# A modulated layer of convolution, gated linear attention and gated feed-forward

A Trainium2 kernel in Tile, and a series of changes to it. Each change is traced through the code, then its result is given.

`drive` walks a list of units. Each unit loads a weight block by DMA into a `raw` tile. Except in the `plain` units, which multiply the raw block itself, ScalarE copies it to an F32R high part, VectorE subtracts to get the low part, and TensorE accumulates three products per block. The sums stand in `psp` banks, of which there are eight. Other work is hung on the units' `early`, `pre`, `mid` and `late` lists: the modulation sums of `mod_steps`, the level-by-level attention scores of `gla_level`, the convolution and the norms. Most activations share the `big` slots, and the long modulation sums share two `macc` slots. Tracked reads and writes order the engines, and a tile's slot is reused only after its last reader.

## The inputs

The reference program's inputs, by name, type and shape:

~~~text
x: float32 [1, 256, 2048]
c: float32 [1, 2048]
w_mod: float32 [1, 2048, 12288]
b_mod: float32 [1, 12288]
mix_pre_w: float32 [1, 2048]
mix_post_w: float32 [1, 2048]
w_in: float32 [1, 2048, 6160]
conv_w: float32 [1, 3, 1024]
gate_w2: float32 [1, 16, 512]
gate_b: float32 [1, 512]
gla_norm_w: float32 [1, 256]
w_out: float32 [1, 2048, 2048]
ffn_pre_w: float32 [1, 2048]
ffn_post_w: float32 [1, 2048]
w_up: float32 [1, 2048, 11264]
ffn_conv_w: float32 [1, 3, 11264]
w_down: float32 [1, 5632, 2048]
~~~

## The kernel

This version passes the check below.

~~~python
from contextlib import ExitStack
import concourse.bass as bass
from concourse import mybir
from concourse._compat import with_exitstack
F32 = mybir.dt.float32
F32R = mybir.dt.float32r
BF16 = mybir.dt.bfloat16
U8 = mybir.dt.uint8
AF = mybir.ActivationFunctionType
ALU = mybir.AluOpType
AX = mybir.AxisListType
P = 128
D = 2048
T = 256
KT = D // P
DFF = 5632
EPS = 1e-6
NMIX = 48
HEADS = 4
TAU = 16.0
QS = 128.0 ** -0.5
CHUNKS = (2, 4, 5, 5)
NMASK = 6
NBIG = 26
GEND = -3
FULL = (6, 10, 14)
NRAW = 4
NHI = 3
NLO = 2
NHF = 3
class Unit:
    def __init__(self, prep, low, mm, fin=()):
        self.prep, self.low, self.mm, self.fin = prep, low, mm, fin
        self.early, self.pre, self.mid, self.late = [], [], [], []
def spread(steps, units):
    places = [p for u in units for p in (u.early, u.mid)]
    for i, f in enumerate(steps):
        places[i * len(places) // len(steps)].append(f)
def drive(units):
    due = {}
    n = len(units)
    units[0].prep()
    units[0].low()
    units[1].prep()
    for i, u in enumerate(units):
        for f in u.early:
            f()
        if i + 2 < n:
            units[i + 2].prep()
        if i + 1 < n:
            units[i + 1].low()
        for f in u.pre:
            f()
        u.mm()
        for f in u.mid:
            f()
        for f in due.pop(i, ()):
            f()
        for f in u.late:
            f()
        for lag, f in enumerate(u.fin):
            due.setdefault(i + 1 + lag, []).append(f)
    for i in sorted(due):
        for f in due[i]:
            f()
@with_exitstack
def layer_kernel(ctx: ExitStack, tc, x, c, w_mod, b_mod, mix_pre_w, mix_post_w, w_in, conv_w, gate_w2, gate_b,
                 gla_norm_w, w_out, ffn_pre_w, ffn_post_w, w_up, ffn_conv_w, w_down, ident_in, masks_in, out):
    nc = tc.nc
    x, out = x[0], out[0]
    w_mod, w_in, w_out, w_up, w_down = w_mod[0], w_in[0], w_out[0], w_up[0], w_down[0]
    const = ctx.enter_context(tc.tile_pool(name="const", bufs=1))
    small = ctx.enter_context(tc.tile_pool(name="small", bufs=1))
    big = ctx.enter_context(tc.tile_pool(name="big", bufs=NBIG))
    wts = ctx.enter_context(tc.tile_pool(name="wts", bufs=2))
    psp = ctx.enter_context(tc.tile_pool(name="psp", bufs=8, space=bass.MemoryType.PSUM))
    uid = [0]
    def nm(s):
        uid[0] += 1
        return f"{s}_{uid[0]}"
    def slot(shape, dt=F32):
        return big.tile(shape, dt, tag="big", name=nm("big"))
    def bank(shape):
        return psp.tile(shape, F32, tag="ps", name=nm("ps"))
    def col(n, name, dt=F32):
        return const.tile([P, n], dt, tag=name, name=name)
    def raw_tile(shape):
        return wts.tile(shape, F32, tag="raw", name=nm("raw"), bufs=NRAW)
    def stt(o, a, s, b, op0=ALU.mult, op1=ALU.add):
        nc.vector.scalar_tensor_tensor(o, a, s, b, op0=op0, op1=op1)
    def high(raw, shape):
        hi = wts.tile(shape, F32R, tag="wh", name=nm("wh"), bufs=NHI)
        nc.scalar.copy(hi, raw)
        return hi
    def low(raw, hi, shape):
        lo = wts.tile(shape, F32R, tag="wl", name=nm("wl"), bufs=NLO)
        nc.vector.tensor_sub(lo, raw, hi.bitcast(F32))
        return lo
    c_sb = col(KT, "c_sb")
    nc.scalar.dma_start(c_sb, c.rearrange("b (p j) -> p (b j)", j=KT))
    c_act = col(KT, "c_act")
    nc.scalar.activation(c_act, c_sb, AF.Silu)
    ident = col(P, "ident")
    nc.scalar.dma_start(ident, ident_in)
    ones = col(P, "ones")
    nc.gpsimd.memset(ones, 1.0)
    eps_t = col(1, "eps_t")
    nc.gpsimd.memset(eps_t, EPS)
    xs = [[slot([P, 1024]) for _ in range(2)] for _ in range(2)]
    NSV = 58
    sv_r = const.tile([NSV, P], F32, tag="sv_r", name="sv_r")
    sv = col(NSV, "sv")
    def small_columns():
        ps = bank([P, NSV])
        nc.tensor.transpose(ps, sv_r, ident[:NSV, :NSV])
        nc.vector.tensor_copy(sv, ps)
    pre_c, fpre_c = sv[:, 0:16], sv[:, 16:32]
    def conv_c(k, o):
        return sv[:, 32 + k * 8 + o:33 + k * 8 + o]
    fcw = const.tile([P, 3, 88], F32, tag="fcw", name="fcw")
    def load_fcw():
        fr = slot([88, 3, P])
        nc.gpsimd.dma_start(fr, ffn_conv_w.rearrange("l k (o p) -> (l o) k p", p=P))
        ps = bank([P, 3, 88])
        for k in range(3):
            nc.tensor.transpose(ps[:, k, :], fr[:, k, :], ident[:88, :88])
        nc.scalar.copy(fcw, ps)
    gla = {}
    alr_w = const.tile([P, KT, 16], F32, tag="alr_w", name="alr_w")
    def load_small():
        nc.gpsimd.dma_start(sv_r[0:16, :], mix_pre_w.rearrange("l (o p) -> (l o) p", p=P))
        nc.gpsimd.dma_start(sv_r[16:32, :], ffn_pre_w.rearrange("l (o p) -> (l o) p", p=P))
        nc.gpsimd.dma_start(sv_r[32:56, :], conv_w.rearrange("l k (o p) -> (l k o) p", p=P))
        nc.gpsimd.dma_start(sv_r[56:58, :], gla_norm_w.rearrange("l (o p) -> (l o) p", p=P))
        nc.gpsimd.dma_start(alr_w, w_in[:, 6144:6160].rearrange("(k p) n -> p k n", p=P))
    def load_gate():
        gw = gla["w"] = slot([17, 512])
        nc.gpsimd.dma_start(gw[0:16, :], gate_w2[0])
        nc.gpsimd.dma_start(gw[16:17, :], gate_b)
    def load_x(t):
        for h in range(2):
            nc.sync.dma_start(xs[t][h], x[t * P:(t + 1) * P, h * 1024:(h + 1) * 1024])
    masks = const.tile([P, NMASK, P], U8, tag="masks", name="masks")
    def load_masks():
        masks_f = slot([P, NMASK, P])
        nc.gpsimd.dma_start(masks_f, masks_in)
        nc.vector.tensor_copy(masks, masks_f)
    reset = col(T, "reset")
    nc.gpsimd.memset(reset, 1.0)
    for i in range(4):
        nc.gpsimd.memset(reset[:, i * 64:i * 64 + 1], 0.0)
    w_mod_v = w_mod.rearrange("(p j) (s n) -> p j s n", j=KT, s=6)
    b_mod_v = b_mod.rearrange("l (s n) -> l s n", s=6)
    def mod_steps(s0, n, a, w, nj):
        accs, steps, cur = [], [], {}
        def step(j):
            if j == 0:
                if n * w <= 1024:
                    acc = slot([P, n, w])
                else:
                    acc = wts.tile([P, n, w], F32, tag="macc", name=nm("macc"), bufs=2)
                nc.gpsimd.memset(acc, 0.0)
                nc.gpsimd.dma_start(acc[0:1, :, :], b_mod_v[:, s0:s0 + n, a:a + w])
                cur["acc"] = acc
                accs.extend(acc[:, s, :] for s in range(n))
            if j % nj == 0:
                cur["r"] = raw_tile([P, nj, n, w])
                if nj == 1:
                    nc.sync.dma_start(cur["r"][:, 0, :, :], w_mod_v[:, j, s0:s0 + n, a:a + w])
                else:
                    for s in range(n):
                        nc.sync.dma_start(cur["r"][:, :, s, :], w_mod_v[:, j:j + nj, s0 + s, a:a + w])
            stt(cur["acc"], cur["r"][:, j % nj, :, :], c_act[:, j:j + 1], cur["acc"])
        return accs, [lambda j=j: step(j) for j in range(KT)]
    def mod_columns(accs, n, pre, tagname):
        ash = const.tile([P, 2 * n], F32, tag=tagname, name=nm("ash"))
        pss = []
        def products():
            for s in range(2):
                for i in range(n):
                    if i % 4 == 0:
                        pss.append((s, i, min(4, n - i), bank([P, 4, P])))
                    nc.tensor.matmul(pss[-1][3][:, i % 4, :], accs[s][:, i * P:(i + 1) * P], ones,
                                     start=True, stop=True)
        def columns():
            for s, i, m, ps in pss:
                d = ash[:, s * n + i:s * n + i + m]
                if s == 0:
                    nc.vector.tensor_copy(d, ps[:, :m, 0])
                else:
                    stt(d, ps[:, :m, 0], 1.0, pre[:, i:i + m], ALU.add, ALU.mult)
        return ash, products, columns
    def mod_rows(accs, post):
        res = []
        for h in range(2):
            g = slot([P, 1024])
            nc.gpsimd.dma_start(g, post[:, h * 1024:(h + 1) * 1024].rearrange("a n -> (a n)").partition_broadcast(P))
            for q in range(2):
                ps = bank([P, 512])
                s = slice(q * 512, (q + 1) * 512)
                nc.tensor.matmul(ps, ones, accs[0][:, h * 1024 + q * 512:h * 1024 + (q + 1) * 512],
                                 start=True, stop=True)
                nc.vector.tensor_mul(g[:, s], ps, g[:, s])
            res.append(g)
        return res
    def rstd_of(ss, n, name):
        s1 = small.tile([P, 1], F32, tag=name + "s", name=nm(name))
        nc.vector.tensor_reduce(s1, ss[:, :n], AX.X, ALU.add)
        r = small.tile([P, 1], F32, tag=name + "r", name=nm(name))
        nc.scalar.activation(r, s1, AF.Sqrt, bias=eps_t, scale=1.0 / D)
        nc.vector.reciprocal(r, r)
        return r
    def warm_sqrt():
        w = small.tile([P, 1], F32, tag="warm", name=nm("warm"))
        nc.scalar.activation(w, eps_t, AF.Sqrt)
    def square_sum(src, dst):
        jk = wts.tile([P, 512], BF16, tag="junk", name=nm("junk"), bufs=1)
        nc.scalar.activation(jk[:, :src.shape[-1]], src, AF.Square, accum_out=dst)
    def norm_diag(t, name):
        ss = small.tile([P, 4], F32, tag=name + "ss", name=nm(name))
        for h in range(4):
            square_sum(xs[t][h // 2][:, (h % 2) * 512:(h % 2 + 1) * 512], ss[:, h:h + 1])
        r = rstd_of(ss, 4, name)
        dg = small.tile([P, P], F32, tag=f"diag{t}", name=nm(name))
        nc.vector.tensor_scalar_mul(dg, ident, r)
        return dg
    def turn_norm(diags, kts):
        ps = bank([P, 2, T])
        for i, k in enumerate(kts):
            for t in range(2):
                nc.tensor.matmul(ps[:, i, t * P:(t + 1) * P],
                                 xs[t][k // 8][:, (k % 8) * P:(k % 8 + 1) * P], diags[t], start=True, stop=True)
        return ps
    def modulate(ps, kts, ash, n, base, hf):
        for i, k in enumerate(kts):
            b = k - base
            nc.scalar.activation(hf[:, i, :], ps[:, i, :], AF.Identity,
                                 bias=ash[:, b:b + 1], scale=ash[:, n + b:n + b + 1])
    def act_high(kts, hf, hts):
        j, i0, m = kts[0] // 2, kts[0] % 2, len(kts)
        if j not in hts:
            hts[j] = slot([P, 2, 2, T], F32R)
        d, src = hts[j][:, i0:i0 + m, :, :], hf[:, :m, :]
        nc.scalar.copy(d[:, :, 0, :], src)
        return d, src
    def act_low(d, src):
        nc.vector.tensor_sub(d[:, :, 1, :], src, d[:, :, 0, :].bitcast(F32))
    def hf_tile():
        return wts.tile([P, 2, T], F32, tag="hf", name=nm("hf"), bufs=NHF)
    def act_split(dst, src):
        nc.scalar.copy(dst[:, :, 0, :], src)
        nc.vector.tensor_sub(dst[:, :, 1, :], src, dst[:, :, 0, :].bitcast(F32))
    def pairs(a, b):
        res = []
        while a < b:
            e = min(b, a - a % 2 + 2)
            res.append(tuple(range(a, e)))
            a = e
        return res
    bounds = [0]
    for n in CHUNKS:
        bounds.append(bounds[-1] + n)
    names = ("cb0", "cb1", "cc0", "cc1", "cx0", "cx1", "q", "k", "v0", "v1", "r0", "r1")
    proj = {}
    alr = const.tile([17, T], F32, tag="alr", name="alr")
    nc.gpsimd.memset(alr, 1.0)
    hts, h32 = {}, {}
    hf0 = slot([P, CHUNKS[0], T])
    def evac(ci, pair, ps):
        name = names[pair // 2]
        if name not in proj:
            proj[name] = slot([P, 4, T])
        dst = proj[name][:, (pair % 2) * 2:(pair % 2) * 2 + 2, :]
        if ci == 0:
            nc.scalar.activation(dst, ps, AF.Copy, scale=QS if name == "q" else 1.0)
        elif name == "q":
            stt(dst, ps, QS, dst)
        else:
            nc.vector.tensor_add(dst, dst, ps)
    def modulate_chunk(ci, ash):
        k0, k1 = bounds[ci], bounds[ci + 1]
        kept = []
        def first():
            for kts in pairs(k0, k1):
                ps = turn_norm(dg1, kts)
                hf = hf0 if ci == 0 else hf_tile()
                modulate(ps, kts, ash, CHUNKS[ci], k0, hf)
                for i, k in enumerate(kts):
                    h32.setdefault(ci, {})[k] = hf[:, i, :]
                kept.append((kts, hf, act_high(kts, hf, hts) if ci else None))
        def second():
            ps = bank([P, T])
            for kts, hf, parts in kept:
                for i, k in enumerate(kts):
                    nc.tensor.matmul(ps[:16, :], alr_w[:, k, :], hf[:, i, :], start=(k == k0), stop=(k == k1 - 1))
                if parts:
                    act_low(*parts)
            if ci == 0:
                nc.vector.tensor_copy(alr[:16, :], ps[:16, :])
            else:
                nc.vector.tensor_add(alr[:16, :], alr[:16, :], ps[:16, :])
        return first, second
    def in_units(ci):
        k0, n = bounds[ci], CHUNKS[ci]
        if n <= 4:
            groups = [tuple(range(g, g + 4)) for g in list(range(24, 48, 4)) + list(range(0, 24, 4))]
        else:
            groups = [tuple(range(g, g + 3)) for g in (24, 27, 30, 33)] + [(36, 37), (38, 39)]
            for o, m in ((0, 3), (3, 3), (6, 2)):
                groups += [tuple(range(g + o, g + o + m)) for g in (8, 16, 0)]
            groups += [(40, 41, 42), (43, 44, 45), (46, 47)]
        banks = {}
        def unit(tiles, plain):
            m = len(tiles)
            cur = {}
            def prep():
                r = raw_tile([P, n, m * P])
                nc.sync.dma_start(r, w_in[k0 * P:(k0 + n) * P, tiles[0] * P:(tiles[-1] + 1) * P]
                                  .rearrange("(k p) n -> p k n", p=P))
                cur["w"] = (r,) if plain else (high(r, [P, n, m * P]),)
                cur["r"] = r
            def lows():
                if not plain:
                    cur["w"] += (low(cur["r"], cur["w"][0], [P, n, m * P]),)
            def mm():
                w = cur["w"]
                for o, nt in enumerate(tiles):
                    if nt // 2 not in banks:
                        banks[nt // 2] = bank([P, 2, T])
                    ps = banks[nt // 2][:, nt % 2, :]
                    cs = slice(o * P, (o + 1) * P)
                    for kk in range(n):
                        k = k0 + kk
                        st, sp = kk == 0, kk == n - 1
                        if plain:
                            nc.tensor.matmul(ps, w[0][:, kk, cs], h32[ci][k], start=st, stop=sp)
                        else:
                            ht = hts[k // 2]
                            nc.tensor.matmul(ps, w[0][:, kk, cs], ht[:, k % 2, 0, :], start=st, stop=False)
                            nc.tensor.matmul(ps, w[0][:, kk, cs], ht[:, k % 2, 1, :], start=False, stop=False)
                            nc.tensor.matmul(ps, w[1][:, kk, cs], ht[:, k % 2, 0, :], start=False, stop=sp)
            def fin():
                for nt in tiles:
                    if nt % 2 == 1:
                        evac(ci, nt // 2, banks[nt // 2])
            return Unit(prep, lows, mm, [fin])
        return [unit(g, ci == 0 or (ci == len(CHUNKS) - 1 and i in FULL)) for i, g in enumerate(groups)]
    mts = {}
    def conv_pair(i):
        s = slice((i % 2) * 2, (i % 2) * 2 + 2)
        def first():
            cb, cc, cx = (proj[n + str(i // 2)][:, s, :] for n in ("cb", "cc", "cx"))
            nc.vector.tensor_mul(cc, cc, cx)
            for j in range(2):
                nc.scalar.activation(cx[:, j, :], cc[:, j, :], AF.Copy, scale=conv_c(2, 2 * i + j))
            for tap, d in ((1, 1), (0, 2)):
                for j in range(2):
                    stt(cx[:, j, d:], cc[:, j, :T - d], conv_c(tap, 2 * i + j), cx[:, j, d:])
            nc.vector.tensor_mul(cb, cb, cx)
            mts[i] = slot([P, 2, 2, T], F32R)
            nc.scalar.copy(mts[i][:, :, 0, :], cb)
        def second():
            cb = proj["cb" + str(i // 2)][:, s, :]
            nc.vector.tensor_sub(mts[i][:, :, 1, :], cb, mts[i][:, :, 0, :].bitcast(F32))
        return first, second
    flat = lambda a: a.rearrange("p h t -> p (h t)")
    halves = lambda a, w: flat(a).rearrange("p (n a w) -> p n a w", a=2, w=w)
    def gla_gate0():
        b = gla["b"] = slot([P, HEADS, T])
        gla["qk"] = [(slot([P, HEADS, T]), slot([P, HEADS, T])) for _ in range(2)]
        qb, kb = gla["qk"][0]
        pss = []
        for hh in range(2):
            ps = bank([P, 2, T])
            for i in range(2):
                h = hh * 2 + i
                nc.tensor.matmul(ps[:, i, :], gla["w"][:, h * P:(h + 1) * P], alr, start=True, stop=True)
            pss.append(ps)
        gla["z"] = pss
    def gla_gate1():
        qb, kb = gla["qk"][0]
        for hh, ps in enumerate(gla["z"]):
            nc.scalar.activation(qb[:, hh * 2:hh * 2 + 2, :], ps, AF.Abs)
        nc.scalar.activation(kb, qb, AF.Exp, scale=-1.0)
        nc.scalar.activation(qb, kb, AF.Ln, bias=ones[:, 0:1])
    def gla_gate2():
        b, (qb, kb) = gla["b"], gla["qk"][0]
        for hh, ps in enumerate(gla["z"]):
            hs = slice(hh * 2, hh * 2 + 2)
            stt(kb[:, hs, :], ps, 0.0, qb[:, hs, :], ALU.min, ALU.subtract)
        for h in range(HEADS):
            nc.vector.tensor_tensor_scan(b[:, h, :], reset, kb[:, h, :], 0.0, ALU.mult, ALU.add)
        q2, k2 = gla["qk"][1]
        nc.gpsimd.memset(q2, 0.0)
        nc.gpsimd.memset(k2, 0.0)
    def gla_v(t):
        v = gla.setdefault("v", {})
        v[t] = slot([P, 1024])
        for g in range(2):
            ps = bank([P, 4, P])
            for i in range(4):
                nc.tensor.transpose(ps[:, i, :], proj[f"v{g}"][:, i, t * P:(t + 1) * P], ident)
            nc.scalar.copy(v[t][:, g * 512:(g + 1) * 512], ps)
    def gla_s():
        sa = slot([P, 2, HEADS, P])
        gla["s"] = [sa[:, 0, :, :], slot([P, HEADS, P]), sa[:, 1, :, :]]
        nc.gpsimd.memset(sa, 0.0)
    def gla_scores(kb, qb, jt, it):
        ps = bank([P, HEADS, P])
        for h in range(HEADS):
            nc.tensor.matmul(ps[:, h, :], kb[:, h, jt * P:(jt + 1) * P], qb[:, h, it * P:(it + 1) * P],
                             start=True, stop=True)
        return ps
    def mask_of(i):
        return masks[:, i:i + 1, :].to_broadcast([P, HEADS, P])
    def gla_level(lv):
        w = 1 << max(lv, 0)
        pss = []
        def tensors():
            return (gla["b"], *gla["qk"][lv % 2], proj["q"], proj["k"])
        def diff():
            b, qb, kb, q, k = tensors()
            if lv == 0:
                return
            if lv < 6:
                v3 = lambda a: flat(a).rearrange("p (n m) -> p n m", m=2 * w)
                r = halves(b, w)[:, :, 0, w - 1:w].to_broadcast([P, 512 // w, 2 * w])
                nc.vector.tensor_sub(v3(qb), v3(b), r)
            elif lv == 6:
                bl, kl = halves(b, w), halves(kb, w)
                r = bl[:, :, 0, w - 1:w].to_broadcast([P, 8, w])
                nc.vector.tensor_sub(kl[:, :, 0, :], bl[:, :, 0, :], r)
            else:
                r0, r1, r2 = (b[:, :, i:i + 1].to_broadcast([P, HEADS, 64]) for i in (63, 127, 191))
                nc.vector.tensor_sub(kb[:, :, 64:128], b[:, :, 64:128], r1)
                nc.vector.tensor_sub(kb[:, :, 0:64], b[:, :, 0:64], r0)
                nc.vector.tensor_sub(kb[:, :, 0:64], kb[:, :, 0:64], r1)
                nc.vector.tensor_add(qb[:, :, 192:256], b[:, :, 192:256], r2)
        def decay():
            b, qb, kb, q, k = tensors()
            if lv == 0:
                r = halves(b, 1)
                nc.vector.tensor_sub(halves(qb, 1)[:, :, 1, :], r[:, :, 1, :], r[:, :, 0, :])
                nc.scalar.activation(halves(qb, 1)[:, :, 1, :], halves(qb, 1)[:, :, 1, :], AF.Exp, scale=1.0 / TAU)
            elif lv < 6:
                nc.scalar.activation(halves(kb, w)[:, :, 0, :], halves(qb, w)[:, :, 0, :], AF.Exp, scale=-1.0 / TAU)
                nc.scalar.activation(halves(qb, w)[:, :, 1, :], halves(qb, w)[:, :, 1, :], AF.Exp, scale=1.0 / TAU)
            elif lv == 6:
                kl = halves(kb, w)[:, :, 0, :]
                nc.scalar.activation(kl, kl, AF.Exp, scale=-1.0 / TAU)
                nc.scalar.activation(halves(qb, w)[:, :, 1, :], halves(b, w)[:, :, 1, :], AF.Exp, scale=1.0 / TAU)
            else:
                nc.scalar.activation(kb[:, :, 0:128], kb[:, :, 0:128], AF.Exp, scale=-1.0 / TAU)
                nc.scalar.activation(qb[:, :, 128:192], b[:, :, 128:192], AF.Exp, scale=1.0 / TAU)
                nc.scalar.activation(qb[:, :, 192:256], qb[:, :, 192:256], AF.Exp, scale=1.0 / TAU)
        def mult():
            b, qb, kb, q, k = tensors()
            for o, a, i in ((kb, k, 0), (qb, q, 1)):
                if lv == 0 and i == 0:
                    continue
                d = halves(o, w)[:, :, i, :]
                nc.vector.tensor_mul(d, d, halves(a, w)[:, :, i, :])
        def products():
            b, qb, kb, q, k = tensors()
            if lv == -1:
                pss.extend(gla_scores(k, q, t, t) for t in range(2))
            elif lv == 7:
                pss.append(gla_scores(kb, qb, 0, 1))
            else:
                pss.extend(gla_scores(k if lv == 0 else kb, qb, t, t) for t in range(2))
        def put():
            s = gla["s"]
            if lv == 7:
                nc.scalar.copy(s[1], pss[0])
                return
            for t, ps in enumerate(pss):
                if lv >= 4:
                    for j0 in range(0, P, 2 * w):
                        nc.scalar.copy(s[2 * t][j0:j0 + w, :, j0 + w:j0 + 2 * w], ps[j0:j0 + w, :, j0 + w:j0 + 2 * w])
                else:
                    nc.vector.copy_predicated(s[2 * t], mask_of(lv + 1), ps)
        return diff, decay, mult, products, put
    def gla_out():
        st = {}
        def outputs():
            v, s = gla["v"], gla["s"]
            st["ss"] = small.tile([P, 2 * HEADS], F32, tag="gss", name="gss")
            st["ps"] = []
            for t in range(2):
                for g in range(2):
                    ps = bank([P, 2, 256])
                    for i in range(2):
                        h = g * 2 + i
                        hs = slice(h * 256, (h + 1) * 256)
                        if t == 0:
                            nc.tensor.matmul(ps[:, i, :], s[0][:, h, :], v[0][:, hs], start=True, stop=True)
                        else:
                            nc.tensor.matmul(ps[:, i, :], s[1][:, h, :], v[0][:, hs], start=True, stop=False)
                            nc.tensor.matmul(ps[:, i, :], s[2][:, h, :], v[1][:, hs], start=False, stop=True)
                    st["ps"].append(ps)
        def norms():
            ss = st["ss"]
            for t in range(2):
                for h in range(HEADS):
                    square_sum(st["ps"][2 * t + h // 2][:, h % 2, :], ss[:, t * 4 + h:t * 4 + h + 1])
            rs = small.tile([P, 2 * HEADS], F32, tag="grs", name="grs")
            nc.scalar.activation(rs, ss, AF.Sqrt, bias=eps_t, scale=1.0 / 256)
            nc.vector.reciprocal(rs, rs)
            st["rs"] = rs
        def scaled():
            rs = st["rs"]
            st["o"] = []
            for t in range(2):
                o = slot([P, 4, 256])
                for h in range(HEADS):
                    nc.scalar.activation(o[:, h, :], st["ps"][2 * t + h // 2][:, h % 2, :], AF.Copy,
                                         scale=rs[:, t * 4 + h:t * 4 + h + 1])
                st["o"].append(o)
        def turn(e2):
            st[e2] = ps = bank([P, 2, T])
            for i in range(2):
                for t in range(2):
                    nc.tensor.transpose(ps[:, i, t * P:(t + 1) * P], st["o"][t][:, e2, i * P:(i + 1) * P], ident)
        def gate(e2):
            r = proj[f"r{e2 // 2}"][:, (e2 % 2) * 2:(e2 % 2) * 2 + 2, :]
            for i in range(2):
                stt(r[:, i, :], st[e2][:, i, :], sv[:, 56 + i:57 + i], r[:, i, :], ALU.mult, ALU.mult)
            mts[4 + e2] = slot([P, 2, 2, T], F32R)
            act_split(mts[4 + e2], r)
        return outputs, norms, scaled, turn, gate
    def gate_silu(g):
        nc.scalar.activation(proj[f"r{g}"], proj[f"r{g}"], AF.Silu)
    ssy = [small.tile([P, 4], F32, tag=f"ssy{t}", name=f"ssy{t}") for t in range(2)]
    zs = [[None, None], [None, None]]
    gpw = []
    def z_part(t, n, ps):
        if zs[t][n // 2] is None:
            zs[t][n // 2] = slot([P, 1024])
        cs = slice((n % 2) * 512, (n % 2 + 1) * 512)
        square_sum(ps, ssy[t][:, n:n + 1])
        nc.vector.tensor_mul(zs[t][n // 2][:, cs], ps, gpw[n // 2][:, cs])
    def dense(ps, a, i, t, w, kk, ns, st, sp):
        ts_ = slice(t * P, (t + 1) * P)
        nc.tensor.matmul(ps, a[:, i, 0, ts_], w[0][:, kk, ns], start=st, stop=False)
        nc.tensor.matmul(ps, a[:, i, 0, ts_], w[1][:, kk, ns], start=False, stop=False)
        nc.tensor.matmul(ps, a[:, i, 1, ts_], w[0][:, kk, ns], start=False, stop=sp)
    def out_units(nh):
        pss, ws = {}, {}
        def block(k, t):
            for n in range(2):
                dense(pss[t, n], mts[k // 2], k % 2, t, ws[k // 2], k % 2, slice(n * 512, (n + 1) * 512),
                      k == 0, k == 15)
        def unit(k2):
            cur = {}
            def prep():
                r = raw_tile([P, 2, 1024])
                nc.sync.dma_start(r, w_out[k2 * 256:(k2 + 1) * 256, nh * 1024:(nh + 1) * 1024]
                                  .rearrange("(k p) n -> p k n", p=P))
                cur["w"] = (high(r, [P, 2, 1024]),)
                cur["r"] = r
            def lows():
                cur["w"] += (low(cur["r"], cur["w"][0], [P, 2, 1024]),)
            def mm():
                if not pss:
                    pss.update({(t, n): bank([P, 512]) for t in range(2) for n in range(2)})
                ws[k2] = cur["w"]
                todo = [(2 * k2, 0), (2 * k2, 1), (2 * k2 + 1, 0), (2 * k2 + 1, 1)]
                if k2 == 6:
                    todo = [(12, 0), (13, 0)]
                elif k2 == 7:
                    todo = [(14, 0), (15, 0), (12, 1), (13, 1), (14, 1), (15, 1)]
                for k, t in todo:
                    block(k, t)
            def fin():
                for t in range(2):
                    for n in range(2):
                        z_part(t, nh * 2 + n, pss[t, n])
            return Unit(prep, lows, mm, [fin] if k2 == 7 else [])
        return [unit(k2) for k2 in range(8)]
    h2 = {}
    gs = [None] * 11
    part = {}
    def ffn_stages(og, mode, pss):
        gi, val = og % 11, og >= 11
        ch = og * 4 if not val else 44 + gi * 4
        st = {}
        def taps(o0):
            for tap, d in ((1, 1), (0, 2)):
                for o in range(o0, o0 + 2):
                    stt(st["c"][:, o, d:], st["u"][o][:, :T - d], fcw[:, tap, ch + o:ch + o + 1], st["c"][:, o, d:])
        def first():
            if mode == "part":
                part[og] = slot([P, 4, T])
                for o in range(4):
                    nc.scalar.copy(part[og][:, o, :], pss[o])
                return
            st["u"] = pss
            if mode == "rest":
                st["u"] = [part[og][:, o, :] for o in range(4)]
                for u, ps in zip(st["u"], pss):
                    nc.vector.tensor_add(u, u, ps)
            st["c"] = slot([P, 4, T])
            if not val:
                gs[gi] = st["c"]
            for o in range(4):
                nc.scalar.activation(st["c"][:, o, :], st["u"][o], AF.Copy, scale=fcw[:, 2, ch + o:ch + o + 1])
            if mode == "all":
                taps(0)
        def second():
            if mode == "rest":
                taps(0)
            taps(2)
        def third():
            if val:
                nc.vector.tensor_mul(gs[gi], gs[gi], st["c"])
            else:
                nc.scalar.activation(st["c"], st["c"], AF.Silu)
        def both():
            first()
            second()
        return [first] if mode == "part" else [both, third] if og == 21 else [first, second, third]
    def up_units(og, ks, mode):
        c0 = og * 512 if og < 11 else DFF + (og - 11) * 512
        pss = []
        def unit(k0):
            cur = {}
            def prep():
                r = raw_tile([P, 4, 512])
                nc.sync.dma_start(r, w_up[k0 * P:(k0 + 4) * P, c0:c0 + 512].rearrange("(k p) n -> p k n", p=P))
                cur["w"] = (high(r, [P, 4, 512]),)
                cur["r"] = r
            def lows():
                cur["w"] += (low(cur["r"], cur["w"][0], [P, 4, 512]),)
            def mm():
                wh, wl = cur["w"]
                if k0 == ks[0]:
                    pss.extend(bank([P, T]) for _ in range(4))
                for kk in range(4):
                    k = k0 + kk
                    ht = h2[k // 2]
                    st, sp = (k == ks[0]), (k == ks[-1])
                    for o in range(4):
                        cs = slice(o * P, (o + 1) * P)
                        nc.tensor.matmul(pss[o], wh[:, kk, cs], ht[:, k % 2, 0, :], start=st, stop=False)
                        nc.tensor.matmul(pss[o], wh[:, kk, cs], ht[:, k % 2, 1, :], start=False, stop=False)
                        nc.tensor.matmul(pss[o], wl[:, kk, cs], ht[:, k % 2, 0, :], start=False, stop=sp)
            return Unit(prep, lows, mm, ffn_stages(og, mode, pss) if k0 + 4 > ks[-1] else [])
        return [unit(k0) for k0 in range(ks[0], ks[-1], 4)]
    NK = DFF // P
    LASTK = 4
    down = {"ps": {}}
    gts = {}
    def finish_row(t):
        r = rstd_of(ssy[t], 4, f"rz{t}")
        for h in range(2):
            stt(xs[t][h], zs[t][h], r, xs[t][h])
            nc.sync.dma_start(out[t * P:(t + 1) * P, h * 1024:(h + 1) * 1024], xs[t][h])
    def down_unit(k):
        cur = {}
        def prep():
            r = raw_tile([P, 2048])
            nc.sync.dma_start(r, w_down[k * P:(k + 1) * P, :])
            r3 = r.rearrange("p (k n) -> p k n", k=1)
            cur["r"] = r3
            if k < NK - LASTK:
                cur["w"] = (high(r3, [P, 1, 2048]),)
            else:
                down[k] = ([], [])
                for h in range(2):
                    hi = slot([P, 1, 1024], F32R)
                    nc.scalar.copy(hi, r3[:, :, h * 1024:(h + 1) * 1024])
                    down[k][0].append(hi)
            if k % 2 == 0:
                gts[k // 2] = slot([P, 2, 2, T], F32R)
                nc.scalar.copy(gts[k // 2][:, :, 0, :], gs[k // 4][:, k % 4:k % 4 + 2, :])
        def lows():
            if k < NK - LASTK:
                cur["w"] += (low(cur["r"], cur["w"][0], [P, 1, 2048]),)
            else:
                for h in range(2):
                    lo = slot([P, 1, 1024], F32R)
                    nc.vector.tensor_sub(lo, cur["r"][:, :, h * 1024:(h + 1) * 1024], down[k][0][h].bitcast(F32))
                    down[k][1].append(lo)
            if k % 2 == 0:
                g = gts[k // 2]
                nc.vector.tensor_sub(g[:, :, 1, :], gs[k // 4][:, k % 4:k % 4 + 2, :], g[:, :, 0, :].bitcast(F32))
        def mm():
            if k < NK - LASTK:
                down[k] = cur["w"]
                todo = {0: [(0, 0)], 1: [(1, 0), (0, 1), (1, 1)]}.get(k, [(k, 0), (k, 1)])
                for kk, t in todo:
                    for n in range(4):
                        if kk == 0:
                            down["ps"][t, n] = bank([P, 512])
                        dense(down["ps"][t, n], gts[kk // 2], kk % 2, t, down[kk], 0,
                              slice(n * 512, (n + 1) * 512), kk == 0, False)
            elif k == NK - 1:
                for t in range(2):
                    for n in range(4):
                        for kl in range(NK - LASTK, NK):
                            his, los = down[kl]
                            dense(down["ps"][t, n], gts[kl // 2], kl % 2, t, (his[n // 2], los[n // 2]), 0,
                                  slice((n % 2) * 512, (n % 2 + 1) * 512), False, kl == NK - 1)
        def fin():
            for t in range(2):
                zs[t][0] = zs[t][1] = None
            for t in range(2):
                for n in range(4):
                    z_part(t, n, down["ps"][t, n])
                finish_row(t)
        return Unit(prep, lows, mm, [fin] if k == NK - 1 else [])
    accs, steps = mod_steps(0, 2, bounds[0] * P, CHUNKS[0] * P, 4)
    dg1 = []
    for j, f in enumerate(steps):
        f()
        if j in (0, 4):
            load_x(j // 4)
        if j == 0:
            load_small()
        if j in (7, 11):
            dg1.append(norm_diag(j // 4 - 1, f"n1{j // 4 - 1}"))
    small_columns()
    ash, products, columns = mod_columns(accs, CHUNKS[0], pre_c[:, :CHUNKS[0]], "ash0")
    products()
    columns()
    for f in modulate_chunk(0, ash):
        f()
    chunks = [in_units(ci) for ci in range(len(CHUNKS))]
    outs = [out_units(nh) for nh in range(2)]
    owait = outs[0] + outs[1]
    allin = [u for c in chunks for u in c] + owait
    ends = []
    for c in chunks:
        ends.append((ends[-1] if ends else 0) + len(c))
    at = 0
    for ci in range(1, len(CHUNKS)):
        n, us = CHUNKS[ci], chunks[ci - 1]
        st = {}
        st["accs"], steps = mod_steps(0, 2, bounds[ci] * P, n * P, 2 if n <= 4 else 1)
        spread(steps, allin[at:ends[ci - 1] - 3])
        at = ends[ci - 1] - 3
        def cols(ci=ci, n=n, st=st):
            st["ash"], products, st["columns"] = mod_columns(st["accs"], n, pre_c[:, bounds[ci]:bounds[ci + 1]], f"ash{ci}")
            products()
        def mod0(ci=ci, st=st):
            st["columns"]()
            st["m"] = modulate_chunk(ci, st["ash"])
            st["m"][0]()
        us[-2].early.append(cols)
        us[-2].late.append(mod0)
        us[-1].mid.append(lambda st=st: st["m"][1]())
    tail = chunks[-1] + owait
    gacc, gsteps = mod_steps(2, 1, 0, 2048, 1)
    spread(gsteps, allin[at:ends[-1] + GEND])
    owait[max(GEND + 1, 4)].late.append(lambda: gpw.extend(mod_rows(gacc, mix_post_w)))
    f1, fsteps = mod_steps(3, 2, 0, 1024, 1)
    spread(fsteps, allin[ends[-1] + GEND:-3])
    st_f = {}
    def f_columns(i, accs):
        st_f[i], products, columns = mod_columns(accs, 8, fpre_c[:, i * 8:i * 8 + 8], f"ashf{i}")
        products()
        columns()
    chunks[1][0].late.append(load_gate)
    chunks[1][0].late.append(load_masks)
    tail[0].late.append(gla_gate0)
    tail[1].early.append(gla_gate1)
    tail[1].late.append(gla_gate2)
    levels = [-1, 0, 1, 2, 3, 4, 5, 6, 7]
    tail[3].late.append(gla_s)
    tail[7].late.append(lambda: gla_v(0))
    tail[8].late.append(lambda: gla_v(1))
    G0 = 3
    for i, lv in enumerate(levels):
        diff, decay, mult, products, put = gla_level(lv)
        if lv >= 0:
            tail[G0 + i].late.append(diff)
            tail[G0 + i + 1].early.append(decay)
            tail[G0 + i + 1].late.append(mult)
        tail[G0 + i + 2].early.append(products)
        tail[G0 + i + 2].late.append(put)
    outputs, norms, scaled, turn, gate = gla_out()
    GO = G0 + len(levels) + 3
    tail[GO].early.append(outputs)
    tail[GO].late.append(norms)
    tail[GO + 1].early.append(scaled)
    tail[17].late.append(lambda: gate_silu(0))
    tail[18].late.append(lambda: gate_silu(1))
    for e in range(4):
        tail[18 + e // 2].late.append(lambda e=e: gate(e))
    for e in range(4):
        tail[17 + e // 2].late.append(lambda e=e: turn(e))
    for i, u in enumerate((9, 12, 13, 15)):
        c1, c2 = conv_pair(i)
        tail[u].late.append(c1)
        tail[u + 1].late.append(c2)
    owait[8].late.append(warm_sqrt)
    owait[9].late.append(load_fcw)
    A = [0, 11, 1, 12, 2, 13, 3, 14, 4, 15]
    s1 = [u for og in A for u in up_units(og, range(8), "part")]
    rest = [[u for og in (g, g + 11) for u in up_units(og, range(8, 16), "rest")] for g in range(5)]
    full = [[u for og in (g, g + 11) for u in up_units(og, range(16), "all")] for g in range(5, 11)]
    s2 = []
    for i in range(6):
        s2 += (rest[i] if i < 5 else []) + full[i]
    def second_norm():
        owait[-1].fin[0]()
        owait[-1].fin = []
        f_columns(0, f1)
        dg2 = []
        for t in range(2):
            ry = rstd_of(ssy[t], 4, f"ry{t}")
            for q in range(4):
                s = slice((q % 2) * 512, (q % 2 + 1) * 512)
                stt(xs[t][q // 2][:, s], zs[t][q // 2][:, s], ry, xs[t][q // 2][:, s])
            dg2.append(norm_diag(t, f"n2{t}"))
        st_f["dg"] = dg2
        norm_part(0, dg2)
    def norm_part(i, dg2):
        for k in range(i * 8, i * 8 + 8, 2):
            hf = hf_tile()
            modulate(turn_norm(dg2, (k, k + 1)), (k, k + 1), st_f[i], 8, i * 8, hf)
            act_low(*act_high((k, k + 1), hf, h2))
    s1[0].pre.append(second_norm)
    f2, fsteps2 = mod_steps(3, 2, 1024, 1024, 1)
    spread(fsteps2, s1[:-2])
    def rest_norm():
        f_columns(1, f2)
        norm_part(1, st_f["dg"])
    s1[-1].pre.append(rest_norm)
    gacc2, gsteps2 = mod_steps(5, 1, 0, 2048, 1)
    spread(gsteps2, s2[4:60])
    def rows2():
        gpw[:] = mod_rows(gacc2, ffn_post_w)
    s2[61].late.append(rows2)
    downs = [down_unit(k) for k in range(NK)]
    downs[4].late.append(warm_sqrt)
    drive([u for c in chunks for u in c] + owait + s1 + s2 + downs)
_INS = ['x', 'c', 'w_mod', 'b_mod', 'mix_pre_w', 'mix_post_w', 'w_in', 'conv_w', 'gate_w2', 'gate_b', 'gla_norm_w',
        'w_out', 'ffn_pre_w', 'ffn_post_w', 'w_up', 'ffn_conv_w', 'w_down']
_OUTS = [((1, 256, 2048), 'float32')]
def _constants():
    import numpy as np
    j = np.arange(P)[:, None]
    i = np.arange(P)[None, :]
    masks = np.zeros((P, NMASK, P), np.float32)
    masks[:, 0] = i == j
    for lv in range(NMASK - 1):
        w = 1 << lv
        m = (i // (2 * w) == j // (2 * w)) & (i // w % 2 == 1) & (j // w % 2 == 0)
        masks[:, lv + 1] = m
    return {"ident": np.eye(P, dtype=np.float32), "masks": masks}
def build(nc, tc_args=None, arrays=None):
    import concourse.tile as _tile
    args = []
    for name, a in arrays.items():
        args.append(nc.dram_tensor(f"in_{name}_dram", a.shape, mybir.dt.from_np(a.dtype), kind="ExternalInput").ap())
    for i, (shape, dtype) in enumerate(_OUTS):
        args.append(nc.dram_tensor(f"out_{i}_dram", shape, getattr(mybir.dt, dtype), kind="ExternalOutput").ap())
    with _tile.TileContext(nc, **(tc_args or {})) as tc:
        with tc.manual_schedule():
            layer_kernel(tc, *args)
def kernel(**inputs):
    import numpy as np
    import concourse.bacc as bacc
    from concourse.bass_utils import run_bass_kernel_spmd
    arrays = {name: np.ascontiguousarray(inputs[name]) for name in _INS}
    arrays.update(_constants())
    nc = bacc.Bacc("TRN2", target_bir_lowering=False, num_devices=1)
    build(nc, None, arrays)
    r = run_bass_kernel_spmd(nc, [{f"in_{n}_dram": a for n, a in arrays.items()}], core_ids=[0])
    return r.results[0]["out_0_dram"]
~~~

## The check

Each version is built for the chip and then run in the instruction-level simulator with its race detector on. The run must end, and the outputs must be finite and agree with the reference within bounds. A version can fail by a data race (a PSUM bank conflict among them), a semaphore race, a deadlock, NaN or inf, wrong values, a read of memory that it has not written, or a refusal by the build. The simulator fills memory that was never written with NaN and refuses most reads of bytes that still belong to an earlier tile. Tile gives a tile its slot at its first write; tiles of one tag take their slots in the order in which the code first writes them, while other ready work may be reordered; a deadlock over slots is found when the kernel is built.

## Change 1, to the kernel above

~~~diff
--- before.py
+++ after.py
@@ -467,7 +467,7 @@
             elif lv == 7:
                 pss.append(gla_scores(kb, qb, 0, 1))
             else:
-                pss.extend(gla_scores(k if lv == 0 else kb, qb, t, t) for t in range(2))
+                pss.extend(gla_scores(kb, qb, t, t) for t in range(2))
         def put():
             s = gla["s"]
             if lv == 7:
~~~

At level 0, `products` in `gla_level` now passes `kb` to `gla_scores` as the key operand, where it passed `proj["k"]` before. Two things are to be checked: whether `kb` holds the keys of the even positions when the level-0 `gla_scores` reads it, and whether `mask_of(1)` keeps every score that comes from the other columns of `kb` out of `gla["s"]`.

For `lv` 0, `tensors()` returns the pair `gla["qk"][0]`. `diff` returns at once, `decay` writes only `halves(qb, 1)[:, :, 1, :]`, and `mult` passes over `kb` by `if lv == 0 and i == 0:`. The last write to `kb` before the products in `tail[6].early` is in `gla_gate2`, in `tail[1].late`: `stt(kb[:, hs, :], ps, 0.0, qb[:, hs, :], ALU.min, ALU.subtract)`. That is the log of the gate, which the scan sums into `b`. The even positions of `kb` therefore hold log gates, not keys.

`kb` is the stationary operand of `gla_scores`, so a key position is an output partition. `masks[:, 1]` is built with `w` = 1 and selects even `j` with `i` = `j` + 1. It keeps out the 64 odd rows of each tile and lets the 64 even rows through, one query each.

Over four heads and two tiles, `copy_predicated` puts 512 products of queries with log gates into `gla["s"]`. `outputs` multiplies them by `v`, so every odd position receives a finite but wrong weight for its left neighbour.

Verdict: it gives wrong values.

Result: the version gave wrong values.

~~~text
output 0 (1, 256, 2048): relative error 2.208e-01 (under 2e-2 is asked for); farthest at (0, 139, 971): -6.064875602722168 for 1.7199501991271973
~~~

## Change 2, to the kernel above

~~~diff
--- before.py
+++ after.py
@@ -21,8 +21,11 @@
 QS = 128.0 ** -0.5
 CHUNKS = (2, 4, 5, 5)
 NMASK = 6
+XRE = 10
+GPW2 = 8
+NA = 10
 NBIG = 26
-GEND = -3
+MODS = (9, 21, 39, 57, 73)
 FULL = (6, 10, 14)
 NRAW = 4
 NHI = 3
@@ -737,8 +740,8 @@
         n, us = CHUNKS[ci], chunks[ci - 1]
         st = {}
         st["accs"], steps = mod_steps(0, 2, bounds[ci] * P, n * P, 2 if n <= 4 else 1)
-        spread(steps, allin[at:ends[ci - 1] - 3])
-        at = ends[ci - 1] - 3
+        spread(steps, allin[at:MODS[ci - 1]])
+        at = MODS[ci - 1]
         def cols(ci=ci, n=n, st=st):
             st["ash"], products, st["columns"] = mod_columns(st["accs"], n, pre_c[:, bounds[ci]:bounds[ci + 1]], f"ash{ci}")
             products()
@@ -751,10 +754,10 @@
         us[-1].mid.append(lambda st=st: st["m"][1]())
     tail = chunks[-1] + owait
     gacc, gsteps = mod_steps(2, 1, 0, 2048, 1)
-    spread(gsteps, allin[at:ends[-1] + GEND])
-    owait[max(GEND + 1, 4)].late.append(lambda: gpw.extend(mod_rows(gacc, mix_post_w)))
+    spread(gsteps, allin[at:MODS[3]])
+    owait[max(MODS[3] + 1 - ends[-1], 4)].late.append(lambda: gpw.extend(mod_rows(gacc, mix_post_w)))
     f1, fsteps = mod_steps(3, 2, 0, 1024, 1)
-    spread(fsteps, allin[ends[-1] + GEND:-3])
+    spread(fsteps, allin[MODS[3]:MODS[4]])
     st_f = {}
     def f_columns(i, accs):
         st_f[i], products, columns = mod_columns(accs, 8, fpre_c[:, i * 8:i * 8 + 8], f"ashf{i}")
@@ -822,7 +825,7 @@
             act_low(*act_high((k, k + 1), hf, h2))
     s1[0].pre.append(second_norm)
     f2, fsteps2 = mod_steps(3, 2, 1024, 1024, 1)
-    spread(fsteps2, s1[:-2])
+    spread(fsteps2, allin[MODS[4]:] + s1[:-2])
     def rest_norm():
         f_columns(1, f2)
         norm_part(1, st_f["dg"])
~~~

The slice bounds of the modulation steps become the table `MODS`, and the steps of `f2` start in the last units of `owait` instead of in `s1`. Two things are to be checked: whether each `mod_steps` accumulator is complete before its `mod_columns` or `mod_rows` reads it, and whether the `macc` slot that `f2` takes has had its last reader by then.

The chunks have 12, 12, 18 and 18 units, so `ends` is 12, 24, 42, 60, and `allin` has 76 units with the 16 of `owait`. `MODS` gives the ranges 0:9, 9:21, 21:39, 39:57 and 57:73. By `i * len(places) // len(steps)` the sixteenth steps fall in units 8, 20, 37, 55 and 72. Their readers stand later: `cols` in units 10, 22 and 40, `mod_rows` in `owait[4]`, which is unit 64, and `second_norm` in unit 76. The steps of `f2` now have 3 + 18 units and 42 places. The last takes place 39, `s1[16].mid`, and `rest_norm` reads in `s1[19].pre`. Every accumulator is complete when read.

`macc` has two slots, taken in turn by the sums of chunks 2 and 3, `gacc`, `f1`, `f2` and `gacc2`. `f2` is first written by its `memset` in unit 73. `f1` then holds one slot until unit 76. The other was `gacc`'s, whose last readers are the matmuls of `mod_rows` in unit 64. `gacc2` begins in `s2[4]`, after `f1` and `f2` have been read.

Verdict: it passes the check.

Result: the version passed the check.

## Change 3, on top of change 2

~~~diff
--- before.py
+++ after.py
@@ -109,7 +109,7 @@
     nc.gpsimd.memset(ones, 1.0)
     eps_t = col(1, "eps_t")
     nc.gpsimd.memset(eps_t, EPS)
-    xs = [[slot([P, 1024]) for _ in range(2)] for _ in range(2)]
+    xs = [[None, None], [None, None]]
     NSV = 58
     sv_r = const.tile([NSV, P], F32, tag="sv_r", name="sv_r")
     sv = col(NSV, "sv")
@@ -142,6 +142,7 @@
         nc.gpsimd.dma_start(gw[16:17, :], gate_b)
     def load_x(t):
         for h in range(2):
+            xs[t][h] = slot([P, 1024])
             nc.sync.dma_start(xs[t][h], x[t * P:(t + 1) * P, h * 1024:(h + 1) * 1024])
     masks = const.tile([P, NMASK, P], U8, tag="masks", name="masks")
     def load_masks():
@@ -650,7 +651,7 @@
             return Unit(prep, lows, mm, ffn_stages(og, mode, pss) if k0 + 4 > ks[-1] else [])
         return [unit(k0) for k0 in range(ks[0], ks[-1], 4)]
     NK = DFF // P
-    LASTK = 4
+    LASTK = 3
     down = {"ps": {}}
     gts = {}
     def finish_row(t):
@@ -797,14 +798,15 @@
         tail[u].late.append(c1)
         tail[u + 1].late.append(c2)
     owait[8].late.append(warm_sqrt)
+    for t in range(2):
+        owait[XRE + t].late.append(lambda t=t: load_x(t))
     owait[9].late.append(load_fcw)
-    A = [0, 11, 1, 12, 2, 13, 3, 14, 4, 15]
+    A = [0, 11, 1, 12, 2, 13, 3, 14, 4, 15][:NA]
     s1 = [u for og in A for u in up_units(og, range(8), "part")]
-    rest = [[u for og in (g, g + 11) for u in up_units(og, range(8, 16), "rest")] for g in range(5)]
-    full = [[u for og in (g, g + 11) for u in up_units(og, range(16), "all")] for g in range(5, 11)]
     s2 = []
-    for i in range(6):
-        s2 += (rest[i] if i < 5 else []) + full[i]
+    for g in (0, 5, 1, 6, 2, 7, 3, 8, 4, 9, 10):
+        for og in (g, g + 11):
+            s2 += up_units(og, range(8, 16), "rest") if og in A else up_units(og, range(16), "all")
     def second_norm():
         owait[-1].fin[0]()
         owait[-1].fin = []
@@ -831,12 +833,12 @@
         norm_part(1, st_f["dg"])
     s1[-1].pre.append(rest_norm)
     gacc2, gsteps2 = mod_steps(5, 1, 0, 2048, 1)
-    spread(gsteps2, s2[4:60])
+    spread(gsteps2, s2[4:58])
     def rows2():
         gpw[:] = mod_rows(gacc2, ffn_post_w)
-    s2[61].late.append(rows2)
     downs = [down_unit(k) for k in range(NK)]
     downs[4].late.append(warm_sqrt)
+    downs[GPW2].late.append(rows2)
     drive([u for c in chunks for u in c] + owait + s1 + s2 + downs)
 _INS = ['x', 'c', 'w_mod', 'b_mod', 'mix_pre_w', 'mix_post_w', 'w_in', 'conv_w', 'gate_w2', 'gate_b', 'gla_norm_w',
         'w_out', 'ffn_pre_w', 'ffn_post_w', 'w_up', 'ffn_conv_w', 'w_down']
~~~

`load_x` takes new tiles and runs again late in `owait`, `s2` is reordered, `LASTK` becomes 3, and `rows2` moves to `downs[GPW2]`. Two things are to be checked: whether every use of `xs` meets a loaded tile holding the right rows, and whether `psp` has a bank that `mod_rows` can get beside `down["ps"]` at that unit.

The opening calls `load_x` at steps 0 and 4, before `norm_diag` at steps 7 and 11. The last reads of those tiles are in `turn_norm(dg1, kts)` for chunk 3, in unit 40 of `allin`, and nothing has written them since the load. `owait[10]` and `owait[11]` load the same rows `t * P:(t + 1) * P` into new tiles, ahead of `second_norm` in `s1[0].pre`. Each use of `xs` meets the right rows.

`downs[0].mm` first writes four banks for `t` = 0 and `downs[1].mm` four for `t` = 1. That is all eight of `psp`. They accumulate until `kl == NK - 1`, and only `z_part` in the last unit's `fin` reads them.

`rows2` in `downs[8].late` asks for a ninth with `ps = bank([P, 512])` in `mod_rows`. A bank comes free only after `z_part` multiplies it by `gpw[n // 2]`, and that `gpw` is the `g` that `mod_rows` must compute from the missing bank. The circle is closed. The matmuls of `downs[9]` wait behind on TensorE, so the three `wh` and four `raw` slots fill as well.

Verdict: it deadlocks.

Result: the version deadlocked.

~~~text
DeadlockException: Deadlock detected!
Tile raw_1127_10020 (needed by I-10021, InstDMACopy from kernel.py::666) is waiting for a slot of tag 'raw' of pool 'wts' (bufs=4); all of that tag's slots are held by raw_1107_9878, raw_1117_9926, raw_1120_9957, raw_1124_9989.
Tile ps_1112_9912 (needed by I-9913, InstMatmult from kernel.py::205) is waiting for a slot of tag 'ps' of pool 'psp' (bufs=8); all of that tag's slots are held by ps_1073_9610, ps_1074_9614, ps_1075_9618, ps_1076_9622, ps_1081_9658, ps_1082_9662, ps_1083_9666, ps_1084_9670.
Tile wh_1121_9959 (needed by I-9960, InstTensorCopy from kernel.py::96) is waiting for a slot of tag 'wh' of pool 'wts' (bufs=3); all of that tag's slots are held by wh_1105_9849, wh_1108_9880, wh_1118_9928.
[cut]
~~~

## Change 4, to the kernel above

~~~diff
--- before.py
+++ after.py
@@ -754,7 +754,7 @@
     spread(gsteps, allin[at:ends[-1] + GEND])
     owait[max(GEND + 1, 4)].late.append(lambda: gpw.extend(mod_rows(gacc, mix_post_w)))
     f1, fsteps = mod_steps(3, 2, 0, 1024, 1)
-    spread(fsteps, allin[ends[-1] + GEND:-3])
+    spread(fsteps, allin[ends[-1] + GEND:-1])
     st_f = {}
     def f_columns(i, accs):
         st_f[i], products, columns = mod_columns(accs, 8, fpre_c[:, i * 8:i * 8 + 8], f"ashf{i}")
@@ -806,12 +806,11 @@
         owait[-1].fin[0]()
         owait[-1].fin = []
         f_columns(0, f1)
+        ry = [rstd_of(ssy[t], 4, f"ry{t}") for t in range(2)]
         dg2 = []
         for t in range(2):
-            ry = rstd_of(ssy[t], 4, f"ry{t}")
-            for q in range(4):
-                s = slice((q % 2) * 512, (q % 2 + 1) * 512)
-                stt(xs[t][q // 2][:, s], zs[t][q // 2][:, s], ry, xs[t][q // 2][:, s])
+            for h in range(2):
+                stt(xs[t][h], zs[t][h], ry[t], xs[t][h])
             dg2.append(norm_diag(t, f"n2{t}"))
         st_f["dg"] = dg2
         norm_part(0, dg2)
~~~

The steps of `f1` spread over two more units of `owait`, and `second_norm` computes both `ry` first and updates each half of `xs` with one 1024-column `stt`. Two things are to be checked: whether the last `f1` step is issued before `f_columns(0, f1)` reads the accumulator, and whether `ry[0]` and `ry[1]` each scale their own complete `zs` rows.

`ends[-1] + GEND` is 57 and `allin` has 76 units, so `allin[57:-1]` holds 18 units with 36 places. Step 15 takes place 15 * 36 // 16 = 33, the `mid` list of unit 73. `f_columns(0, f1)` runs inside `second_norm` in `s1[0].pre`, which is unit 76. All sixteen `stt` updates are issued before the matmuls that read the accumulator, and the tracked dependence on that tile makes the matmuls wait. `f2` starts in unit 76 in the slot of `gacc`, last read in unit 64, so it does not displace `f1`.

The `fin` of `outs[0]`, due in unit 68, filled columns 0 and 1 of each `ssy[t]` and the tile `zs[t][0]`. `owait[-1].fin[0]()` fills columns 2 and 3 and `zs[t][1]` before either `rstd_of`, so each sum covers four parts. The `ry` tiles have the tags `ry0r` and `ry1r`, one slot each, so both live together. One `stt` over `[P, 1024]` covers the two 512-column pieces of before, writes over its own third operand element by element, and precedes `norm_diag(t, ...)`.

Verdict: it passes the check.

Result: the version passed the check.

## Change 5, on top of change 2

This one passes the check and is taken as given; later changes start from it.

~~~diff
--- before.py
+++ after.py
@@ -22,12 +22,11 @@
 CHUNKS = (2, 4, 5, 5)
 NMASK = 6
 XRE = 10
-GPW2 = 8
 NA = 10
-NBIG = 26
-MODS = (9, 21, 39, 57, 73)
+NBIG = 23
+MODS = (9, 20, 35, 54, 73)
 FULL = (6, 10, 14)
-NRAW = 4
+NRAW = 5
 NHI = 3
 NLO = 2
 NHF = 3
@@ -142,6 +141,7 @@
         nc.gpsimd.dma_start(gw[16:17, :], gate_b)
     def load_x(t):
         for h in range(2):
+            xs[t][h] = slot([P, 1024])
             nc.sync.dma_start(xs[t][h], x[t * P:(t + 1) * P, h * 1024:(h + 1) * 1024])
     masks = const.tile([P, NMASK, P], U8, tag="masks", name="masks")
     def load_masks():
@@ -193,10 +193,8 @@
                 else:
                     stt(d, ps[:, :m, 0], 1.0, pre[:, i:i + m], ALU.add, ALU.mult)
         return ash, products, columns
-    def mod_rows(accs, post):
-        res = []
-        for h in range(2):
-            g = slot([P, 1024])
+    def mod_rows(accs, post, parts):
+        for h, g in enumerate(parts):
             nc.gpsimd.dma_start(g, post[:, h * 1024:(h + 1) * 1024].rearrange("a n -> (a n)").partition_broadcast(P))
             for q in range(2):
                 ps = bank([P, 512])
@@ -204,8 +202,7 @@
                 nc.tensor.matmul(ps, ones, accs[0][:, h * 1024 + q * 512:h * 1024 + (q + 1) * 512],
                                  start=True, stop=True)
                 nc.vector.tensor_mul(g[:, s], ps, g[:, s])
-            res.append(g)
-        return res
+        return parts
     def rstd_of(ss, n, name):
         s1 = small.tile([P, 1], F32, tag=name + "s", name=nm(name))
         nc.vector.tensor_reduce(s1, ss[:, :n], AX.X, ALU.add)
@@ -650,7 +647,7 @@
             return Unit(prep, lows, mm, ffn_stages(og, mode, pss) if k0 + 4 > ks[-1] else [])
         return [unit(k0) for k0 in range(ks[0], ks[-1], 4)]
     NK = DFF // P
-    LASTK = 4
+    LASTK = 3
     down = {"ps": {}}
     gts = {}
     def finish_row(t):
@@ -755,7 +752,7 @@
     tail = chunks[-1] + owait
     gacc, gsteps = mod_steps(2, 1, 0, 2048, 1)
     spread(gsteps, allin[at:MODS[3]])
-    owait[max(MODS[3] + 1 - ends[-1], 4)].late.append(lambda: gpw.extend(mod_rows(gacc, mix_post_w)))
+    owait[max(MODS[3] + 1 - ends[-1], 4)].late.append(lambda: gpw.extend(mod_rows(gacc, mix_post_w, [slot([P, 1024]) for _ in range(2)])))
     f1, fsteps = mod_steps(3, 2, 0, 1024, 1)
     spread(fsteps, allin[MODS[3]:MODS[4]])
     st_f = {}
@@ -797,14 +794,15 @@
         tail[u].late.append(c1)
         tail[u + 1].late.append(c2)
     owait[8].late.append(warm_sqrt)
+    for t in range(2):
+        owait[XRE + t].late.append(lambda t=t: load_x(t))
     owait[9].late.append(load_fcw)
-    A = [0, 11, 1, 12, 2, 13, 3, 14, 4, 15]
+    A = [0, 11, 1, 12, 2, 13, 3, 14, 4, 15][:NA]
     s1 = [u for og in A for u in up_units(og, range(8), "part")]
-    rest = [[u for og in (g, g + 11) for u in up_units(og, range(8, 16), "rest")] for g in range(5)]
-    full = [[u for og in (g, g + 11) for u in up_units(og, range(16), "all")] for g in range(5, 11)]
     s2 = []
-    for i in range(6):
-        s2 += (rest[i] if i < 5 else []) + full[i]
+    for g in (0, 5, 1, 6, 2, 7, 3, 8, 4, 9, 10):
+        for og in (g, g + 11):
+            s2 += up_units(og, range(8, 16), "rest") if og in A else up_units(og, range(16), "all")
     def second_norm():
         owait[-1].fin[0]()
         owait[-1].fin = []
@@ -831,12 +829,13 @@
         norm_part(1, st_f["dg"])
     s1[-1].pre.append(rest_norm)
     gacc2, gsteps2 = mod_steps(5, 1, 0, 2048, 1)
-    spread(gsteps2, s2[4:60])
+    spread(gsteps2, s2[4:58])
     def rows2():
-        gpw[:] = mod_rows(gacc2, ffn_post_w)
-    s2[61].late.append(rows2)
+        g = wts.tile([P, 2048], F32, tag="macc", name="gpw2", bufs=2)
+        gpw[:] = mod_rows(gacc2, ffn_post_w, [g[:, 0:1024], g[:, 1024:2048]])
     downs = [down_unit(k) for k in range(NK)]
     downs[4].late.append(warm_sqrt)
+    s2[59].late.append(rows2)
     drive([u for c in chunks for u in c] + owait + s1 + s2 + downs)
 _INS = ['x', 'c', 'w_mod', 'b_mod', 'mix_pre_w', 'mix_post_w', 'w_in', 'conv_w', 'gate_w2', 'gate_b', 'gla_norm_w',
         'w_out', 'ffn_pre_w', 'ffn_post_w', 'w_up', 'ffn_conv_w', 'w_down']
~~~

## Change 6, on top of change 5

~~~diff
--- before.py
+++ after.py
@@ -141,7 +141,6 @@
         nc.gpsimd.dma_start(gw[16:17, :], gate_b)
     def load_x(t):
         for h in range(2):
-            xs[t][h] = slot([P, 1024])
             nc.sync.dma_start(xs[t][h], x[t * P:(t + 1) * P, h * 1024:(h + 1) * 1024])
     masks = const.tile([P, NMASK, P], U8, tag="masks", name="masks")
     def load_masks():
@@ -571,8 +570,8 @@
                     todo = [(14, 0), (15, 0), (12, 1), (13, 1), (14, 1), (15, 1)]
                 for k, t in todo:
                     block(k, t)
-            def fin():
-                for t in range(2):
+            def fin(ts=(0, 1)):
+                for t in ts:
                     for n in range(2):
                         z_part(t, nh * 2 + n, pss[t, n])
             return Unit(prep, lows, mm, [fin] if k2 == 7 else [])
@@ -775,7 +774,7 @@
         if lv >= 0:
             tail[G0 + i].late.append(diff)
             tail[G0 + i + 1].early.append(decay)
-            tail[G0 + i + 1].late.append(mult)
+            tail[G0 + i + 1].pre.append(mult)
         tail[G0 + i + 2].early.append(products)
         tail[G0 + i + 2].late.append(put)
     outputs, norms, scaled, turn, gate = gla_out()
@@ -804,16 +803,19 @@
         for og in (g, g + 11):
             s2 += up_units(og, range(8, 16), "rest") if og in A else up_units(og, range(16), "all")
     def second_norm():
-        owait[-1].fin[0]()
+        fin, = owait[-1].fin
         owait[-1].fin = []
-        f_columns(0, f1)
+        st_f[0], products, columns = mod_columns(f1, 8, fpre_c[:, 0:8], "ashf0")
+        products()
         dg2 = []
         for t in range(2):
+            fin((t,))
             ry = rstd_of(ssy[t], 4, f"ry{t}")
             for q in range(4):
                 s = slice((q % 2) * 512, (q % 2 + 1) * 512)
                 stt(xs[t][q // 2][:, s], zs[t][q // 2][:, s], ry, xs[t][q // 2][:, s])
             dg2.append(norm_diag(t, f"n2{t}"))
+        columns()
         st_f["dg"] = dg2
         norm_part(0, dg2)
     def norm_part(i, dg2):
~~~

`load_x` now writes the original `xs` tiles both times, `mult` moves to `pre`, and `second_norm` runs `fin` per row tile between `products()` and `columns()`. Two things are to be checked: whether eight `psp` banks suffice for `products()` while `pss` is still unread, and whether 23 `big` slots suffice with `xs` live from the first load to `finish_row`.

At `second_norm`, `pss` of `outs[1]` holds four banks, and `products()` takes four more for 2 * 8 column blocks, four to a bank. Nothing asks for a bank until `columns()` has read its four. These then serve `turn_norm` and `s1[0].mm`. Eight banks suffice there.

`load_x` now writes the same four `xs` tiles twice, so they stay live from the first load to `finish_row`. In `tail[1]` the live `big` tiles are these 4, 12 of `proj`, `hts[5]` to `hts[7]`, `b`, and both pairs of `qk`. That is 24 for 23 slots. The last to be first written is `k2`, by `nc.gpsimd.memset(k2, 0.0)`, and it gets none.

`sa` comes later in the same tag, so level -1 cannot `put`. Level 1 writes its decay into `k2`, so its score banks in `tail[7].early` are never first written, and every later `ps` tile waits behind them in tag order. `tail[7]` to `tail[17]` need such banks, and the last readers of `hts[5]` to `hts[7]` are among them. No `hts` slot returns, `proj` and `xs` are read later still, and the weight loads fill `raw`.

Verdict: it deadlocks.

Result: the version deadlocked.

~~~text
DeadlockException: Deadlock detected!
Tile big_325_2343 (needed by I-2417, InstMemset from kernel.py::394) is waiting for a slot of tag 'big' of pool 'big' (bufs=23); all of that tag's slots are held by big_109_483, big_116_545, big_197_1223, big_1_82, big_2_83, big_306_2221, big_309_2231, big_321_2339, big_322_2340, big_323_2341, big_324_2342, big_3_84, big_44_238, big_49_258, big_4_85, big_54_278, big_59_297, big_64_317, big_69_337, big_74_357, big_78_373, big_85_397, big_94_428.
Tile raw_374_2758 (needed by I-2759, InstDMACopy from kernel.py::171) is waiting for a slot of tag 'raw' of pool 'wts' (bufs=5); all of that tag's slots are held by raw_352_2587, raw_355_2627, raw_358_2642, raw_363_2671, raw_366_2686.
If the tiles on a line above must be live at the same time, raise bufs= for their tag or give some of them another tag.
[cut]
~~~
